# A change to a kernel

A Trainium2 kernel in Tile. Each change is traced through the code before it is run; then its result is given, and at the end why.

## The inputs

From the reference program:

~~~python
D_MODEL = 1024
BATCH = 1
SEQ = 1024
DEPTH = 2
N_MIXERS = 2
N_META = 16
POOL_WINDOWS = (2, 4, 8, 16)
N_POOL_GROUPS = len(POOL_WINDOWS)
POOL_GC = D_MODEL // N_POOL_GROUPS
HEAD_DIM = 64
N_HEADS = D_MODEL // (2 * HEAD_DIM)
V_DIM = 2 * HEAD_DIM
Q_BLOCK = 128
N_BUCKETS = 32
MAX_DISTANCE = 128
D_FF = ((8 * D_MODEL + 3 * 256 - 1) // (3 * 256)) * 256
N_POOL_LAYERS = (DEPTH + 1) // 2
N_ATTN_LAYERS = DEPTH // 2
RMS_EPS = 1e-6
NEG_INF = -1e30
kernel_name = "hybrid_pool_diffattn_swiglu"
_drawn_inputs = setup_inputs
def setup_inputs(seed: int = 0) -> dict:
    key = jax.random.key(seed)
    ks = jax.random.split(key, 20)
    f32 = jnp.float32
    nrm = lambda k, s, sc: jax.random.normal(k, s, f32) * sc
    D, F = D_MODEL, D_FF
    return {
        "x": nrm(ks[0], (BATCH, SEQ, D), 1.0),
        "meta_tokens": nrm(ks[1], (N_META, D), 1.0),
        "rel_bias": nrm(ks[2], (N_BUCKETS, N_HEADS), 0.5),
        "mix_norm_g": 1.0 + nrm(ks[3], (DEPTH, D), 0.05),
        "ffn_norm_g": 1.0 + nrm(ks[4], (DEPTH, D), 0.05),
        "pool_w": nrm(ks[5], (N_POOL_LAYERS, N_POOL_GROUPS, POOL_GC, POOL_GC), POOL_GC ** -0.5),
        "pool_scale": 1.0 + nrm(ks[6], (N_POOL_LAYERS, D), 0.1),
        "attn_w_qkv": nrm(ks[7], (N_ATTN_LAYERS, D, 3 * D), D ** -0.5),
        "attn_w_o": nrm(ks[8], (N_ATTN_LAYERS, D, D), D ** -0.5),
        "lambda_q1": nrm(ks[9], (N_ATTN_LAYERS, HEAD_DIM), 0.1),
        "lambda_k1": nrm(ks[10], (N_ATTN_LAYERS, HEAD_DIM), 0.1),
        "lambda_q2": nrm(ks[11], (N_ATTN_LAYERS, HEAD_DIM), 0.1),
        "lambda_k2": nrm(ks[12], (N_ATTN_LAYERS, HEAD_DIM), 0.1),
        "subln_g": 1.0 + nrm(ks[13], (N_ATTN_LAYERS, V_DIM), 0.05),
        "ffn_w_gate": nrm(ks[14], (DEPTH, D, F), D ** -0.5),
        "ffn_w_up": nrm(ks[15], (DEPTH, D, F), D ** -0.5),
        "ffn_w_down": nrm(ks[16], (DEPTH, F, D), F ** -0.5),
        "final_norm_g": 1.0 + nrm(ks[17], (D,), 0.05),
    }
def setup_inputs(seed=0):
    import zlib
    import numpy as np
    out = dict(_drawn_inputs(seed))
    spreads = {}
    factors = {}
    for name, (base, spread) in spreads.items():
        noise = np.random.default_rng([zlib.crc32(name.encode()), seed]).standard_normal(out[name].shape)
        drawn = base * np.exp(spread * noise) if base else spread * noise
        out[name] = __import__('jax').numpy.asarray(drawn.astype(out[name].dtype))
    for name, factor in factors.items():
        out[name] = (out[name] * factor).astype(out[name].dtype)
    return out
~~~

## The kernel

This version passes the check below. Parts that the changes do not touch are left out, as marked.

~~~python
import math
from contextlib import ExitStack, nullcontext
import numpy as np
import concourse.bass as bass
import concourse.tile as tile
from concourse import mybir
F32 = mybir.dt.float32
F32R = mybir.dt.float32r
AF = mybir.ActivationFunctionType
ALU = mybir.AluOpType
AX = mybir.AxisListType
P = 128
D = 1024
KT = D // P
N_META = 16
SEQ = 1024
L = SEQ + N_META
F = 2816
FT = F // P
NH = 8
HD = 64
WC = (348, 348, 344)
C0 = (0, 348, 696)
NCH = 3
WMAX = 348
XW = 384
HALO = 16
BANDW = P + HALO
# ... lines 29 to 35 stand in the diff
OUTS = ({0: 0, 2: 1, 4: 3, 6: 5, 7: 7}, PAIRS, PAIRS)
JOB = 6
NPRE = 3
EARLY = 4
HALF = 512
OFF1 = {1: 0, 2: 512, 0: 768}
W1 = {1: 512, 2: 256, 0: 256}
NT = 6
NRING = 5
PLAN = [1, 0, 1, 2, 1, 0, 2, 13]
PLANB = [4, 3, 2, 6, 0, 3, 2, 1]
PLAN6 = [1, 5, 1, 2, 1, 13, 1, 1]
PLAN6B = [3, 2, 0, 4, 0, 0, 3, 3]
PLAN7 = [3, 4, 1, 1, 0, 2, 10, 0]
PLAN7B = [8, 1, 4, 7, 0, 9, 1, 3]
KB = 116
NKB = 9
NBUCK = 32
# ... lines 54 to 59 left out
VCOLS = {"mix0": 0, "ffn0": 8, "mix1": 16, "ffn1": 24, "fin": 32, "pscale": 40, "subg": 48}
PACE = {1: (1, 0.75, 1, 1, 0.7), 2: (4, 1, 1, 1.5, 0.7)}
ORD = {getattr(mybir.EngineType, n) for n in ("PE","Activation","DVE","Pool",)}
def kblocks(n):
    return [(b, min(KB, L - b * KB)) for b in range(-(-n // KB))]
def drain(*gens):
    gens = list(gens)
    while gens:
        for g in list(gens):
            if next(g, gens) is gens:
                gens.remove(g)
def fill(gen, n):
    for _ in range(n):
        next(gen, None)
def weave(main, side):
    debt = 0.0
    for lead in side:
        debt += lead or 0.0
        while debt >= 1.0:
            next(main, None)
            debt -= 1.0
def seq(*gens):
    for g in gens:
        yield from g
class Trunk:
    def __init__(self, ctx, tc, ap):
        self.ctx, self.tc, self.nc, self.ap = ctx, tc, tc.nc, ap
        nc = self.nc
        self.const = ctx.enter_context(tc.tile_pool(name="const", bufs=1))
        self.xnp = ctx.enter_context(tc.tile_pool(name="xnp", bufs=6))
# ... lines 90 to 96 stand in the diff
        c = self.const
        self.ident = c.tile([P, P], F32, name="ident")
        self.ones = c.tile([P, P], F32, name="ones")
        self.vec = c.tile([P, 49], F32, name="vec")
        self.eps = c.tile([P, 1], F32, name="eps")
        self.flip = c.tile([P, P], F32, name="flip")
        nc.vector.memset(self.ones, 1.0)
        nc.vector.memset(self.eps, EPS)
        self.hs = None
        self.pre = {0: {"w": {}}}
    def gcol(self, nm, k):
        o = VCOLS[nm] + k
        return self.vec[:, o : o + 1]
    def psb(self, nm):
        return self.psB.tile([P, 512], F32, tag="b", name=nm)
    def psa(self, nm):
        return self.psA.tile([P, 2, 512], F32, tag="a", name=nm)
    def slot(self, i, dt, nm):
        return self.keep.tile([P, 3 * WMAX], dt, tag=f"d{i}", name=nm)
    def small(self, dt, nm):
        return self.keep.tile([P, WMAX], dt, tag="ah", bufs=7, name=nm)
    def fetch_w(self, src, pool, nm, tag, raw=None):
# ... lines 119 to 122 left out
    def split_w(self, raw, pool, nm, tag, eng=None, pieces=1):
# ... lines 124 to 128 left out
        else:
            wh = pool.tile([P, D], F32R, tag=f"{tag}h", name=f"{nm}_h")
            wl = pool.tile([P, D], F32R, tag=f"{tag}l", name=f"{nm}_l")
        nc.scalar.copy(wh, raw)
        step = D // pieces
        for o in range(0, D, step):
            sl = slice(o, o + step)
            eng.tensor_tensor(wl[:, sl], raw[:, sl], wh[:, sl].bitcast(F32), op=ALU.subtract)
        return wh, wl
    def load_w(self, src, pool, nm, tag, eng=None, pieces=1):
        return self.split_w(*self.fetch_w(src, pool, nm, tag), eng, pieces)
    def mm3(self, out, w, x, first, last, skip=False):
        nc = self.nc
        wh, wl = w
        xh, xl = x
        nc.tensor.matmul(out, wh, xh, start=first, stop=False, skip_group_check=skip)
        nc.tensor.matmul(out, wh, xl, start=False, stop=False, skip_group_check=skip)
        nc.tensor.matmul(out, wl, xh, start=False, stop=last, skip_group_check=skip)
# ... lines 147 to 153 stand in the diff
        late = []
        for k in range(KT):
            if ys:
                next(ys)
# ... lines 158 to 167 stand in the diff
                terms.append(sq)
            elif k:
                eng = nc.vector if (ys and k > LASTPOOL) or (w > WMAX and k % 2) else nc.gpsimd
                def add(eng=eng, acc=acc, x=(acc if n else prev), sq=sq):
                    eng.tensor_tensor(acc[:, :w], x[:, :w], sq[:, :w], op=ALU.add)
                if ys and eng is nc.vector:
                    late.append(add)
                else:
                    add()
                n = 1
            else:
                n = 0
            prev = sq
        for _ in range(lag):
            yield
        if ys:
# ... lines 184 to 190 stand in the diff
    def rstd_tail(self, out, terms, w, nm, wide=False, ps=None):
        nc = self.nc
        acc = terms[0]
        if wide:
            pair = self.psa(f"msr_{nm}")
# ... lines 196 to 209 stand in the diff
                src = st[:n, 2, c0:c1]
                nc.vector.tensor_reduce(src, ps[:n, : nt * ncol].rearrange("p (i j) -> p j i", j=ncol)[:, c0:c1, :], op=ALU.add, axis=AX.X)
            nc.scalar.activation(st[:n, 0, c0:c1], src, AF.Sqrt, bias=self.eps[:n], scale=1.0 / D)
            nc.vector.reciprocal(st[:n, 1, c0:c1], st[:n, 0, c0:c1])
        yield
# ... lines 215 to 220 stand in the diff
        out = {}
        drain(self.rstd_gen(out, h, a, b, nm, lag))
        return out[nm]
    def norm_gen(self, out, h, c, a, b, g, nm, lag=9, npool=3, acc=None, wide=False, ps=None):
        nc = self.nc
        w = b - a
        o = {}
        yield from self.rstd_gen(o, h, a, b, nm, lag, wide) if acc is None else self.rstd_tail(o, acc, w, nm, wide, ps)
        r = o[nm]
        yield
        xh = self.xnp.tile([P, KT, XW], F32R, tag="xx", name=f"xh_{nm}")
        xl = self.xnp.tile([P, KT, XW], F32R, tag="xx", name=f"xl_{nm}")
        for k in range(KT):
            t = self.tp.tile([P, WMAX], F32, tag="xt", bufs=3, name=f"xt_{nm}_{k}")
            nc.vector.scalar_tensor_tensor(t[:, :w], h[:, k, a:b], self.gcol(g, k), r[:, :w], op0=ALU.mult, op1=ALU.mult)
            nc.scalar.copy(xh[:, k, a:b], t[:, :w])
            eng = nc.gpsimd if (k % 2 == 1 and k // 2 < npool) else nc.vector
            eng.tensor_tensor(xl[:, k, a:b], t[:, :w], xh[:, k, a:b].bitcast(F32), op=ALU.subtract)
            yield
        out[c] = (xh, xl)
    def norm_split(self, h, c, a, b, g, nm, lag=9, npool=3):
        out = {}
        drain(self.norm_gen(out, h, c, a, b, g, nm, lag, npool))
        return out[c]
    def new_h(self, nm, cs=range(NCH)):
        pools = (self.keep, self.keep, self.hp2)
        return [pools[c].tile([P, KT, WMAX], F32, tag=f"h{c}", name=f"h{c}_{nm}") for c in cs]
    def open_ffn_pools(self, ctx):
        tc = self.tc
        self.fp = ctx.enter_context(tc.tile_pool(name="fp", bufs=7, reuse_waits="tile"))
        self.tp = ctx.enter_context(tc.tile_pool(name="tp", bufs=2, reuse_waits="tile"))
        self.hp2 = ctx.enter_context(tc.tile_pool(name="hp2", bufs=1, reuse_waits="tile"))
    def band_setup(self, mx, raw):
        nc = self.nc
        zero = self.tp.tile([P, WMAX], F32, tag="xt", bufs=3, name="zero")[:, :ZPAD]
# ... lines 256 to 263 left out
            g = slice(2 * j, 2 * j + 2)
            nc.vector.tensor_copy(body[:, g, :BANDW], raw[j][:, : 2 * BANDW].rearrange("p (g n) -> p g n", g=2))
        self.bt0 = []
        for g in range(4):
            d = raw[g // 2][:, 2 * BANDW + (g % 2) * HALO : 2 * BANDW + (g % 2) * HALO + HALO]
            nm = f"bt0_{g}"
            t = self.fp.tile([P, WMAX], F32R, tag="al", name=nm) if g % 2 else self.small(F32R, nm)
            nc.gpsimd.tensor_copy(t[:, HALO:256], body[:, g, HALO:256].bitcast(F32))
            nc.gpsimd.tensor_copy(t[:, :HALO], d)
            nc.gpsimd.tensor_tensor(self.bdl[:, g, :], d, t[:, :HALO].bitcast(F32), op=ALU.subtract)
            self.bt0.append(t)
    def tok_tile(self, c):
        n = WC[c] + (HALO if c else 0)
        return self.xnp.tile([P, 3, D], F32, tag="xx", name=f"tr_{c}"), [min(P, n - P * j) for j in range(3)]
    def tok_load(self, c, tok, order=(0, 1, 2)):
        nc, ap = self.nc, self.ap
        lead = HALO if c else 0
        xl, rows = tok
# ... lines 282 to 287 stand in the diff
        nc = self.nc
        xh = self.xnp.tile([P, 3, D], F32R, tag="xx", name=f"th_{c}")
        xl = self.xnp.tile([P, 3, D], F32R, tag="xx", name=f"tl_{c}")
        st = [self.tp.tile([P, 3], F32, tag="tst", bufs=6, name=f"tst_{c}_{j}") for j in range(3)]
        def stat(j):
            r = rows[j]
            nc.scalar.activation(xl[:r, j, :], raw[:r, j, :], AF.Square, accum_out=st[j][:r, 0:1])
            nc.scalar.activation(st[j][:r, 1:2], st[j][:r, 0:1], AF.Sqrt, bias=self.eps[:r], scale=1.0 / D)
            nc.vector.reciprocal(st[j][:r, 2:3], st[j][:r, 1:2])
        def hi(j, eng):
            r = rows[j]
            rs = st[j][:r, 2:3]
            src = raw[:r, j, :]
            if eng is nc.scalar:
                nc.scalar.activation(xh[:r, j, :], src, AF.Copy, scale=rs)
            else:
                eng.tensor_scalar(xh[:r, j, :], src, rs, None, op0=ALU.mult)
        def lo(j):
            r = rows[j]
            nc.vector.scalar_tensor_tensor(xl[:r, j, :], raw[:r, j, :], st[j][:r, 2:3], xh[:r, j, :].bitcast(F32), op0=ALU.mult, op1=ALU.subtract)
        return xh, xl, stat, hi, lo
    def pool_mm(self, c, ps, k, t, j, start, stop):
        xh, xl, rows = t
# ... lines 311 to 314 left out
        r = rows[j]
# ... lines 316 to 321 left out
        xh, xl, _ = t
        g, fs = k // 2, slice(k * P, k * P + P)
        self.nc.tensor.matmul(ps[:, :HALO], xh[:, 0, fs], self.bdl[:, g, :], start=False, stop=False)
    def pool_split(self, c, ps, ks, pp):
        nc = self.nc
        w = WC[c]
        for k in ks:
            ph = self.small(F32R, f"ph_{c}_{k}")
            nc.scalar.activation(ph[:, :w], ps[k][:, :w], AF.Copy, scale=self.gcol("mix0", k))
            pl = self.fp.tile([P, WMAX], F32R, tag="al", name=f"pl_{c}_{k}")
            pp[k] = ph[:, :w], pl[:, :w]
        for k in ks:
            ph, pl = pp[k]
            nc.vector.scalar_tensor_tensor(pl, ps[k][:, :w], self.gcol("mix0", k), ph.bitcast(F32), op0=ALU.mult, op1=ALU.subtract)
    def pool_out(self, c, m, pp, pw):
# ... lines 337 to 340 left out
        for kk in range(2):
            ww = [t[:, (m // 2) % 2, kk, (m % 2) * P : (m % 2) * P + P] for t in wv]
            self.mm3(ps[:, :w], ww, pp[kk], kk == 0, kk == 1)
        self.nc.vector.scalar_tensor_tensor(h[:, m, :w], ps[:, :w], self.gcol("pscale", m), h[:, m, :w], op0=ALU.mult, op1=ALU.add)
    def start(self, mx, tok, raw_band, pw, pre, nxt, load_rest):
        nc = self.nc
        w = WC[0]
        h = self.hs[0]
        rows = tok[1]
        xh, xl, stat, hi, lo = self.tok_tools(0, *tok)
        t = (xh, xl, rows)
        th1, tl1, stat1, hi1, lo1 = self.tok_tools(1, *nxt)
        self.band_setup(mx, raw_band)
        dm = self.psb("warm")
        for _ in range(NWARM):
            nc.tensor.matmul(dm[:, :P], self.ones, self.ones, start=True, stop=True)
        stat(1)
        hi(1, nc.vector)
# ... lines 359 to 366 stand in the diff
        done = {"gu": {}, "d": {}}
        def gate_up(f, i):
            done["gu"].setdefault(f, []).append(self.split_w(*pre["gu"][f][0][i], nc.gpsimd))
        ps = [self.psb(f"pl_0_{k}") for k in range(4)]
        for i in range(2):
            p2 = self.psa(f"pl_0_{4 + 2 * i}")
            ps += [p2[:, 0, :], p2[:, 1, :]]
        for j in (1, 0, 2):
            jobs = [list(self.pool_mm(0, ps[k], k, t, j, j == 1, j == 2)) for k in range(KT)]
            for i in range(2):
                for k in range(KT):
                    jobs[k][i]()
            if j == 0:
                for k in range(KT):
                    self.pool_edge(ps[k], k, t)
        acc = self.tp.tile([P, WMAX], F32, tag="acc", bufs=3, name="acc_f00")
        terms = [acc]
        pp, sqs = {}, {}
# ... lines 385 to 389 left out
        def square(g):
            for m in (2 * g, 2 * g + 1):
                sq = sqs[m] = self.tp.tile([P, WMAX], F32, tag="sq", bufs=4, name=f"sq_f00_{m}")
                nc.scalar.activation(sq[:, :w], h[:, m, :w], AF.Square)
                if m > NPRE:
                    if m % 2:
                        nc.vector.tensor_tensor(sq[:, :w], sqs[m - 1][:, :w], sq[:, :w], op=ALU.add)
                        terms.append(sq)
                elif m:
                    nc.gpsimd.tensor_tensor(acc[:, :w], (acc if m > 1 else sqs[0])[:, :w], sq[:, :w], op=ALU.add)
        def pl1(ks, j, start, stop):
            for k in ks:
                for mm in self.pool_mm(1, ps1[k], k, t1, j, start, stop):
# ... lines 403 to 406 left out
        def norm():
            ng.append(self.norm_gen(out, h, 0, 0, w, "ffn0", "f00", acc=terms, ps=ms[0]))
            next(ng[0])
        t1 = (th1, tl1, nxt[1])
# ... lines 411 to 415 left out
        steps = {
            "s0": lambda: split(0, 1), "s2": lambda: split(2, 3), "s4": lambda: split(4, 5), "s6": lambda: split(6, 7),
            "m0": lambda: mixed(0), "m1": lambda: mixed(1), "m2": lambda: mixed(2), "m3": lambda: mixed(3),
            "q0": lambda: square(0), "q1": lambda: square(1), "q2": lambda: square(2), "q3": lambda: square(3),
            "t0": lambda: stat1(0), "t1": lambda: stat1(1), "t2": lambda: stat1(2),
            "h0": lambda: hi1(0, V), "h1": lambda: hi1(1, V), "h2": lambda: hi1(2, V),
            "l0": lambda: lo1(0), "l1": lambda: lo1(1), "l2": lambda: lo1(2),
            "g00": lambda: gate_up(0, 0), "g01": lambda: gate_up(0, 1), "g10": lambda: gate_up(1, 0), "g11": lambda: gate_up(1, 1),
            "o": open_banks, "p1": lambda: pl1(ps1, 1, True, False), "p0": lambda: pl1(ps1, 0, False, False), "p2": lambda: pl1(ps1, 2, False, True),
            "a0": lambda: sums(0), "a1": lambda: sums(1), "a2": lambda: sums(2),
            "n": norm, "r": lambda: next(ng[0]), "x": load_rest,
        }
        for nm in START.split():
            steps[nm]()
        ng = ng[0]
        drain(ng)
# ... lines 432 to 434 left out
        return pw, out[0], t1, ps1
    def mix_gen(self, c, tok, pw, terms, lead, rate, given):
        nc = self.nc
        acc = terms[0]
# ... lines 439 to 452 left out
        def square(g):
            for m in (2 * g, 2 * g + 1):
                sq = self.tp.tile([P, WMAX], F32, tag="sq", bufs=4, name=f"sq_f0{c}_{m}")
                nc.scalar.activation(sq[:, :w], h[:, m, :w], AF.Square)
                if m > 5:
                    terms.append(sq)
                elif m:
                    nc.gpsimd.tensor_tensor(acc[:, :w], (acc if m > 1 else pp["sq"])[:, :w], sq[:, :w], op=ALU.add)
                pp["sq"] = sq
# ... lines 462 to 473 left out
    def ffn(self, l, xn, rng, done, head=None, hook=None, tailhook=None, nf=2, pre=None, begin=None, cs=range(NCH)):
# ... lines 475 to 477 left out
        def phase_a(f, c, g, u, by_k=False):
# ... lines 479 to 488 left out
            st = self.tp.tile([P, WMAX], F32, tag="silu", bufs=3, name=f"s_{l}_{f}_{c}")
            nc.scalar.activation(st[:, :w], ps[:, 0, :w], AF.Silu)
            at = st
            nc.vector.tensor_tensor(at[:, :w], ps[:, 1, :w], st[:, :w], op=ALU.mult)
            ah = self.small(F32R, f"ah_{l}_{f}_{c}")
            al = self.fp.tile([P, WMAX], F32R, tag="al", name=f"al_{l}_{f}_{c}")
# ... lines 495 to 515 left out
        for j, fs in enumerate(chunks):
# ... lines 517 to 522 left out
            if first:
# ... lines 524 to 528 left out
                if True:
                    for n, c in enumerate(cs):
                        main = seq(*[phase_a(f, c, *ws[f], True) for f in fs], phase_b(j, fs, c))
                        if head and n + 1 < NCH:
                            weave(main, head(n + 1))
                        drain(main)
                if hook:
                    hook()
            elif j == 1:
                self.nd = 0
                tw = self.twist0(xn)
                run = seq(*[phase_a(f, c, *ws[f]) for c in (1, 0, 2) for f in fs])
                while not next(tw):
                    fill(run, 3)
                while not next(tw):
                    fill(run, 2)
                drain(run)
            elif last:
                drain(self.down0(j - 1, acts), tw)
                for f in fs:
                    load_d(f)
                aa = [seq(*[phase_a(f, c, *ws[f]) for f in fs]) for c in cs]
                drain(seq(aa[0], aa[1], phase_b(j, fs, cs[0])))
                drain(seq(phase_b(j, fs, cs[1], range(HOLD)), aa[2], phase_b(j, fs, cs[1], range(HOLD, KT))), done(cs[0]))
                tailhook(1)
                drain(phase_b(j, fs, cs[2]), done(cs[1]))
                tailhook(0)
                drain(done(cs[2]))
                tailhook(2)
            else:
                sg = {}
                drain(self.gate0(j, xn, sg))
                drain(self.down0(j - 1, acts))
                drain(self.up0(j, xn, sg, acts))
# ... lines 563 to 568 left out
    def unit0(self, src, nm):
        t = self.ring0(nm)
        hi, lo = t[:, :HALF], t[:, HALF:]
# ... lines 572 to 577 left out
    def t0(self, nm):
        tags = ("silu", "sq", "acc", "xt", "sq", "silu", "acc", "xt", "sq", "silu", "acc", "xt", "sq")
        self.nt0 = getattr(self, "nt0", -1) + 1
        tag = tags[self.nt0 % len(tags)]
        return self.tp.tile([P, WMAX], F32, tag=tag, bufs=4 if tag == "sq" else 3, name=nm)
    def twist0(self, xn):
        V = self.nc.vector
        rows = [self.slot(i, F32R, f"tw_{i}") for i in range(8)]
        def row(i):
            return rows[i // 3][:, i % 3 * WMAX : i % 3 * WMAX + WMAX]
        T = self.T0 = {(n, hl, k): row((n - 1) * 8 + hl * 4 + k) for n in (1, 2, 3) for hl in range(2) for k in range(4)}
        for k in range(4):
            for hl in range(2):
                T[4, hl, k] = xn[1][hl][:, k, :WMAX]
        def part(j, i, k):
            return [xn[j][hl][:, 4 * i + k, :WMAX].bitcast(F32) for hl in range(2)]
        def pair(n, k):
            return [T[n, hl, k] for hl in range(2)]
        def diff(nm, a, b, op=ALU.subtract):
            d, e = self.t0(f"{nm}d"), self.t0(f"{nm}e")
# ... lines 598 to 601 left out
        def more(nm, a, b, op):
            d = self.t0(f"{nm}d")
# ... lines 604 to 606 left out
        for k in range(4):
# ... lines 608 to 611 left out
            t2 = more(f"u2_{k}", b11, t3, ALU.add)
            self.split(t2, *pair(2, k))
            yield
            t1 = diff(f"u1_{k}", b12, b11)
            self.split(t1, *pair(1, k))
# ... lines 617 to 627 left out
    def wino0(self, p, nm, src, xn, use):
        nc, ap = self.nc, self.ap
        V, G = nc.vector, nc.gpsimd
        held = {}
        def hold(i, j, b):
            t = held[i, j] = self.t0(f"c{nm}0_{p}_{i}{j}")
# ... lines 634 to 639 left out
        A = {(i + 1, k + 1): raw[i][:, k * HALF : k * HALF + HALF] for i in range(2) for k in range(2)}
        w2 = WC[2]
        xw = self.psa(f"xw_{nm}0_{p}")
        X, W = (xw[:, i, :WMAX] for i in range(2))
# ... lines 644 to 663 left out
        Y = bank("y0")[:, :WMAX]
# ... lines 665 to 681 left out
        Z = bank("z0")[:, :WMAX]
# ... lines 683 to 689 left out
    def gate0(self, p, xn, s):
        def use(i, j, t):
            if j == 2:
                d = self.t0(f"s2_{p}_{i}")[:, : WC[2]]
# ... lines 694 to 697 left out
        yield from self.wino0(p, "g", "gate", xn, use)
    def up0(self, p, xn, s, acts):
        nc = self.nc
        def use(i, j, t):
            d = s.pop((i, j)) if j == 2 else t
            nc.vector.tensor_tensor(d, t, d if j == 2 else s.pop((i, j)), op=ALU.mult)
            ah = self.small(F32R, f"ah0_{p}_{i}_{j}")[:, : WC[j]]
            al = self.fp.tile([P, WMAX], F32R, tag="al", name=f"al0_{p}_{i}_{j}")[:, : WC[j]]
            self.split(d, ah, al)
            acts[2 * p + i, j] = (ah, al)
        yield from self.wino0(p, "u", "up", xn, use)
    def down0(self, p, acts):
# ... lines 710 to 712 left out
        for q in range(2):
            u = [self.unit0(raw[i][:, q * HALF : q * HALF + HALF], f"d0_{p}_{q}{i}") for i in range(2)]
# ... lines 715 to 724 left out
    def setup_bias(self):
# ... lines 726 to 730 left out
        with tc.tile_pool(name="su", bufs=1) as su:
# ... lines 732 to 744 left out
            pr = su.tile([P, 2, HD], F32, name="pr")
            nc.vector.tensor_tensor(pr[:, 0, :], lv[:, 0, :], lv[:, 1, :], op=ALU.mult)
            nc.vector.tensor_tensor(pr[:, 1, :], lv[:, 2, :], lv[:, 3, :], op=ALU.mult)
            sm = su.tile([P, 2], F32, name="sm")
            nc.vector.tensor_reduce(sm, pr, op=ALU.add, axis=AX.X)
# ... lines 750 to 752 left out
            nc.vector.tensor_scalar(self.subg, self.gcol("subg", 0), 1.0 - LAMBDA_INIT, None, op0=ALU.mult)
# ... lines 754 to 762 left out
    def attn_prep(self, h):
        s = self.pre.pop(h, {"w": {}})
        pl = self.ap_pool
        def new(i, n):
            nm = f"qk{i}_{h}"
            t = pl.tile([P, L], F32R, tag=f"qk{i}", name=nm) if h % 2 else self.slot(i, F32R, nm)
            return t[:, :n]
        for m in range(2):
            s["qs", m] = new(m, SEQ)
            s["kd", m] = new(2 + m, L)
        s["kl"] = new(6, L)
        c = 1 - h % 2
        v = self.keep.tile([P, KT, WMAX], F32R, tag=f"h{c}", name=f"vhl_{h}").rearrange("p k n -> p (k n)")
        s["vhl"] = v[:KB, : NKB * 2 * P].rearrange("p (b n) -> p b n", n=2 * P)
# ... lines 777 to 780 left out
    def proj_step(self, h, s, xn, step):
# ... lines 782 to 797 left out
        if wi == 0:
            o -= N_META
            sc = HD ** -0.5
            for m in range(2):
# ... lines 802 to 804 left out
                nc.vector.scalar_tensor_tensor(q[oth, o : o + w], ps[own, :w], sc, q[own, o : o + w].bitcast(F32), op0=ALU.mult, op1=ALU.subtract)
# ... lines 806 to 820 left out
    def v_split(self, h, s, c):
# ... lines 822 to 824 left out
        for i, (kb, rows) in enumerate(kblocks(L)[3 * c : 3 * c + 3]):
            nc.tensor.transpose(pt[:rows, i, :], vt[:, i * KB : i * KB + rows], self.ident)
        full = 3 if c < 2 else 2
        parts = [(0, full, KB)] + ([(2, 3, L - 8 * KB)] if c == 2 else [])
        for i0, i1, rows in parts:
            vh = s["vhl"][:rows, 3 * c + i0 : 3 * c + i1, 0:P]
            vl = s["vhl"][:rows, 3 * c + i0 : 3 * c + i1, P : 2 * P]
            nc.scalar.copy(vh, pt[:rows, i0:i1, :])
            nc.vector.tensor_tensor(vl, pt[:rows, i0:i1, :], vh.bitcast(F32), op=ALU.subtract)
# ... lines 834 to 843 left out
    def scores(self, h, s, i):
# ... lines 845 to 863 left out
        def score(out, m, ka, kb, low):
            if low:
                nc.tensor.matmul(out, qz[m], s["kl"][:, ka:kb], start=False, stop=True)
            else:
                nc.tensor.matmul(out, s["qs", m][:, qsl], s["kd", m][:, ka:kb], start=True, stop=False)
# ... lines 869 to 881 left out
        if nseg == 1:
            tail = t[:, :, w - bw : w]
            nc.vector.tensor_tensor(tail, tail, bias.unsqueeze(1).to_broadcast([P, 2, bw]), op=ALU.add)
            nc.vector.tensor_reduce(negm, t[:, :, :w], op=ALU.max, axis=AX.X, negate=True)
        for m in (1, 0):
            nm = negm[:, m : m + 1]
            if nseg == 2:
                tail = main[m][:, nseg - 1, w - bw : w]
                nc.vector.tensor_tensor(tail, tail, bias, op=ALU.add)
# ... lines 891 to 900 left out
            if k0:
                s2 = self.sp.tile([P, 1], F32, tag="s2", bufs=2, name=f"s2_{h}_{m}")
                nc.scalar.activation(e[:, :k0], ovf[m], AF.Exp, bias=nm, accum_out=s2)
                nc.vector.tensor_tensor(sm, sm, s2, op=ALU.add)
            nc.vector.reciprocal(rs[:, m : m + 1], sm)
            if m:
                nc.vector.tensor_tensor(rs[:, 1:2], rs[:, 1:2], self.lam, op=ALU.mult)
                nc.gpsimd.tensor_scalar(e[:, :n], e[:, :n], rs[:, 1:2], 1.0, op0=ALU.mult, op1=ALU.mult)
            E[m] = e
        nc.vector.scalar_tensor_tensor(E[0][:, :n], E[0][:, :n], rs[:, 0:1], E[1][:, :n], op0=ALU.mult, op1=ALU.subtract)
        nb = -(-n // KB)
        end = min(nb * KB, L)
# ... lines 913 to 915 left out
    def flip_a(self, h, i, a):
# ... lines 917 to 919 left out
        ah = self.ap_pool.tile([KB, NKB, P], F32R, tag="ath", bufs=1, name=f"ath_{h}_{i}")
        al = self.ap_pool.tile([KB, NKB, P], F32R, tag="atl", bufs=1, name=f"atl_{h}_{i}")
        for b0 in range(0, len(bl), 4):
            grp = bl[b0 : b0 + 4]
            pt = self.psb(f"at_{h}_{i}_{b0}").rearrange("p (b n) -> p b n", n=P)
            for j, (kb, rows) in enumerate(grp):
                nc.tensor.transpose(pt[:rows, j, :], a[:, kb * KB : kb * KB + rows], self.ident)
            rows = grp[0][1]
            assert all(r == rows for _, r in grp)
            hv = ah[:rows, b0 : b0 + len(grp), :]
            nc.scalar.copy(hv, pt[:rows, : len(grp), :])
            nc.vector.tensor_tensor(al[:rows, b0 : b0 + len(grp), :], pt[:rows, : len(grp), :], hv.bitcast(F32), op=ALU.subtract)
        return ah, al
    def attend(self, h, s, i, aa, o8, ssq):
# ... lines 934 to 938 left out
        def full(j):
            kb, rows = bl[j]
            nc.tensor.matmul(po[:, : 2 * P], ah[:rows, kb, :], s["vhl"][:rows, kb, :], start=j == 0, stop=j == nl)
        for j in range(nl):
            full(j)
        for kb, rows in bl:
            nc.tensor.matmul(po[:, :P], al[:rows, kb, :], s["vhl"][:rows, kb, :P], start=False, stop=False)
# ... lines 946 to 950 left out
    def finish_head(self, h, o8, ssq):
# ... lines 952 to 956 left out
        nc.gpsimd.tensor_tensor(o8, o8, r8.unsqueeze(2).to_broadcast([P, 8, P]), op=ALU.mult)
        return o8
    def store_head(self, h, o8, ox, rng):
        nc = self.nc
        for j in range(2):
# ... lines 962 to 970 left out
            for p0, p1, hv, lv in pieces:
                src = pt[:, p0 - lo : p1 - lo]
                nc.scalar.activation(hv, src, AF.Copy, scale=self.subg)
                nc.vector.scalar_tensor_tensor(lv, src, self.subg, hv.bitcast(F32), op0=ALU.mult, op1=ALU.subtract)
# ... lines 975 to 982 left out
    def part8(self, t, hl, k):
        o = k * HALF if k < 6 else (2 * hl + k - 6) * HALF
        return (t[0][hl] if k < 6 else t[1][0])[:, o : o + HALF]
    def load_ox(self, j, t, h0, h1):
        lo = HALF * j
        for hl in range(2):
            for a, b in ((h0, min(h1, 6)), (max(h0, 6), h1)):
                if a < b:
                    src = self.odram[a:b, hl, :, lo : lo + HALF].rearrange("h p n -> p h n")
                    o = a * HALF if a < 6 else (2 * hl + a - 6) * HALF
                    dst = t[0][hl] if a < 6 else t[1][0]
                    self.nc.sync.dma_start(dst[:, o : o + (b - a) * HALF].rearrange("p (h n) -> p h n", n=HALF).bitcast(F32), src)
    def wo_early_gen(self, oxs, ws):
        nc = self.nc
        q = HALF // 2
# ... lines 998 to 1015 left out
    def attention(self, xn, rng):
        tc = self.tc
        self.odram = tc.dram_tile((NH, 2, P, SEQ), F32, name="odram")
        with tc.tile_pool(name="att", bufs=1, reuse_waits="tile") as apool, tc.tile_pool(name="att_s", bufs=4, reuse_waits="tile") as sp:
# ... lines 1020 to 1035 left out
            for h in range(NH):
                nxt = None
                if h + 1 < NH:
# ... lines 1039 to 1042 left out
                    plan = PLAN
                    after = PLANB
                    if h == NH - 2:
# ... lines 1046 to 1048 left out
                        plan, after = PLAN6, PLAN6B
                    filler = self.proj_gen(h + 1, nxt, xn, order)
                    if h == NH - 2:
                        filler = seq(filler, self.wo_early_gen(ox, ws))
                else:
                    plan, after = PLAN7, PLAN7B
                o8 = apool.tile([P, 8, P], F32, tag="o8", bufs=2, name=f"o8_{h}")
                ssq = sp.tile([P, 8], F32, tag="ssq", bufs=2, name=f"ssq_{h}")
                for i in range(8):
                    n = plan[i]
# ... lines 1059 to 1134 left out
    def tt(self, nm, dt=F32):
        return self.tmp.tile([P, HALF], dt, tag="t", name=nm)
    def norm_half(self, j, g, nm, out):
# ... lines 1138 to 1140 left out
        for k in range(KT):
            sq = self.tt(f"sq_{nm}_{k}")
            nc.scalar.activation(sq, h[:, k, :], AF.Square)
            if k % 4 == 0:
                accs.append(sq)
            else:
                eng = nc.vector if k > 3 else nc.gpsimd
                eng.tensor_tensor(accs[-1], accs[-1], sq, op=ALU.add)
# ... lines 1149 to 1157 left out
        pr = self.psb(f"mr_{nm}")
        for i in range(4):
            nc.tensor.matmul(pr[:, i * P : i * P + P], st[:, 1, i : i + 1].to_broadcast([P, P]), self.ident, start=True, stop=True)
        r = self.tt(f"r_{nm}")
        nc.scalar.copy(r, pr)
# ... lines 1163 to 1166 left out
        for k in range(KT):
            t = self.tt(f"xt_{nm}_{k}")
            nc.vector.scalar_tensor_tensor(t, h[:, k, :], self.gcol(g, k), r, op0=ALU.mult, op1=ALU.mult)
# ... lines 1170 to 1174 left out
    def split(self, src, hi, lo, eng=None):
        self.nc.scalar.copy(hi, src)
        (eng or self.nc.vector).tensor_tensor(lo, src, hi.bitcast(F32), op=ALU.subtract)
    def unit(self, src, nm, pool=None, tag="u", eng=None, f2=False):
        t = (pool or self.ring).tile([P, 2, HALF], F32R, tag=tag, name=nm)
        hi, lo = t[:, 0, :], t[:, 1, :]
# ... lines 1181 to 1190 left out
    def twist_gen(self, x):
# ... lines 1192 to 1195 left out
        def diff(nm, a, b, op=ALU.subtract, eng=V):
# ... lines 1197 to 1206 left out
        tq = {(n, hl): self.tq.tile([P, 4, HALF], F32R, tag=f"T{n}{hl}", name=f"T{n}{hl}") for n, hl in ((3, 1), (2, 0), (2, 1), (1, 0), (1, 1))}
        self.T = {}
        for k in range(4):
# ... lines 1210 to 1212 left out
            o = (4 + k % 2) * HALF
            self.T[3, 0, k] = x[k // 2][1][0][:, o : o + HALF]
        def pair(n, k):
            return [self.T[n, hl, k] for hl in range(2)]
        for k in range(4):
# ... lines 1218 to 1221 left out
            t2 = more(f"t2_{k}", b11, t3)
            self.split(t2, *pair(2, k))
            yield
            t1 = diff(f"t1_{k}", b12, b11)
            self.split(t1, *pair(1, k))
# ... lines 1227 to 1236 left out
    def acts1(self, ps, f, lo, w, s, ah, al):
# ... lines 1238 to 1240 left out
        nc.vector.tensor_tensor(st[:, :w], ps[:, 1, :w], st[:, :w], op=ALU.mult)
        self.split(st[:, :w], ah[:, s, lo : lo + w], al[:, s, lo : lo + w])
    def plain_up(self, f, x, lo, w, gu, s, a):
        j, o = divmod(lo, HALF)
# ... lines 1245 to 1252 left out
    def gu_units(self, f, nm, late=None):
        ap = self.ap
        raw = self.raw2([ap["gate"][FT + f], ap["up"][FT + f]], f"raw_{nm}")
        return [[self.unit(raw[:, g, i * HALF : i * HALF + HALF], f"{nm}_{g}{i}", *((late, f"e{g}{i}") if late and g + i else ())) for i in range(2)] for g in range(2)]
    def wino(self, p, nm, src, x, use):
        nc, ap = self.nc, self.ap
        V, G = nc.vector, nc.gpsimd
        held = {}
        def hold(i, j, b):
            if nm == "u" and i == j == 1:
                t = self.actp.tile([P, HALF], F32, tag="ex", name=f"c{nm}_{p}_{i}{j}")
# ... lines 1264 to 1272 left out
        A = {(i + 1, k + 1): raw[:, i, k * HALF : k * HALF + HALF] for i in range(2) for k in range(2)}
# ... lines 1274 to 1315 left out
    def new_a(self, p):
        return [self.actp.tile([P, 2, 2 * HALF], F32R, tag=f"a{i}", name=f"a{i}_{p}") for i in "hl"]
    def gate_gen(self, p, x, s):
# ... lines 1319 to 1321 left out
        yield from self.wino(p, "g", "gate", x, use)
    def up_gen(self, p, x, s, a):
        def use(i, j, t):
            self.nc.vector.tensor_tensor(t, t, s.pop((i, j)), op=ALU.mult)
            self.split(t, *(v[:, i, j * HALF : j * HALF + HALF] for v in a))
        yield from self.wino(p, "u", "up", x, use)
# ... lines 1328 to 1338 left out
    def down_gen(self, p, a):
        raw = self.down_raw(p)
        for q in range(4):
            u = self.down_unit(p, raw, q)
            for e in range(2):
                m = 2 * q + e
                for lo in (0, HALF):
                    ps = self.psb(f"yd_{p}_{m}_{lo}")
                    self.down_mm(ps, u, e, a, lo, HALF, (0, 1), True, True)
                    self.down_add(m, lo, HALF, ps)
                yield
    def down_chunk(self, p, us, a, lo, w):
        for m in range(KT):
            ps = self.psb(f"yd_{p}_{m}_{lo}")[:, :w]
            self.down_mm(ps, us[m // 2], m % 2, a, lo, w, (0, 1), True, True)
            self.down_add(m, lo, w, ps)
            yield
    def down_last(self, p, us, a, lo, w):
        ps = [self.psa(f"yd_{p}_0_{lo}")[:, 0, :w]] + [self.psb(f"yd_{p}_{m}_{lo}")[:, :w] for m in range(1, 5)]
        for m in range(5):
            self.down_mm(ps[m], us[m // 2], m % 2, a, lo, w, (0,), True, False)
        yield a[0][:, 1, lo:]
        for m in range(KT):
            if m > 4:
                ps.append(self.psb(f"yd_{p}_{m}_{lo}")[:, :w])
                self.down_mm(ps[m], us[m // 2], m % 2, a, lo, w, (0,), True, False)
            self.down_mm(ps[m], us[m // 2], m % 2, a, lo, w, (1,), False, True)
            self.down_add(m, lo, w, ps[m])
            yield
    def final_rstd(self, c, ro, ys=None, extra=None):
# ... lines 1369 to 1375 stand in the diff
            yield
    def final_out(self, c, ro, pk=()):
        nc, ap = self.nc, self.ap
# ... lines 1379 to 1390 stand in the diff
            yield
    def layer1(self, ox, ws, part):
        nc, tc, ap = self.nc, self.tc, self.ap
        NP = FT // 2
        with ExitStack() as right, ExitStack() as left:
            with tc.using_default_side("right"):
                hp = right.enter_context(tc.tile_pool(name="hp", bufs=1, reuse_waits="tile"))
                self.tmp = right.enter_context(tc.tile_pool(name="tmp", bufs=NT, reuse_waits="tile"))
            self.H = H = hp.tile([P, KT, 2 * HALF], F32, name="H")
            self.hh = [H[:, :, j * HALF : j * HALF + HALF] for j in range(2)]
            for j in range(2):
                nc.sync.dma_start(self.hh[j], self.hdram[:, :, N_META + j * HALF : N_META + j * HALF + HALF])
            x = {}
            wr = []
            for i in range(2):
                t = self.keep.tile([P, KT, WMAX], F32R, tag=f"h{i}", name=f"wor_{i}").rearrange("p k n -> p (k n)")
                raw = self.wp.tile([P, D], F32, tag="raw", bufs=2, name=f"raw_wor_{i}")
                nc.sync.dma_start(raw, ap["wo2"][i])
# ... lines 1409 to 1412 left out
            drain(self.wo_last(ox[0], wr))
            n0 = self.norm_half(0, "ffn1", "f10", x)
            drain(self.wo_gen(list(range(4, KT)) + list(range(4)), ox[1], ws, part), n0)
# ... lines 1416 to 1419 left out
            self.z = [self.actp.tile([P, HALF], F32, tag=f"z{i}", name=f"z{i}") for i in range(4)]
# ... lines 1421 to 1423 left out
            def plain(j, f):
                if f not in gu:
                    gu[f] = self.gu_units(f, f"c{f}{j}")
                yield from self.plain_up(f, x, j * HALF, HALF, gu[f], f % 2, a)
            def paced(gen, side, step):
                for n, _ in enumerate(gen):
                    if n % step == step - 1 and side:
                        if next(side[0], True):
                            side.clear()
            drain(seq(plain(0, 0), plain(0, 1)), n1)
# ... lines 1434 to 1436 left out
            tw = self.twist_gen(x)
            paced(seq(plain(1, 1), plain(1, 0)), [tw], 4)
            paced(self.down_gen(0, a), [tw], 2)
            a = self.new_a(1)
            one = [tw]
            paced(seq(plain(1, 2), plain(1, 3)), one, 4)
            while one and not next(tw):
                pass
            del gu[2]
            paced(seq(plain(0, 3), plain(0, 2)), [tw], 3)
            for p in range(2, NP - 1):
                s = {}
                drain(self.gate_gen(p, x, s))
                drain(self.down_gen(p - 1, a))
                a = self.new_a(p)
                drain(self.up_gen(p, x, s, a))
            p = NP - 1
            drain(tw)
# ... lines 1455 to 1461 stand in the diff
            down = self.down_gen(p - 1, prev)
            drain(aa(0, 1))
            drain(down)
            drain(aa(0, 2))
            drain(aa(0, 0))
            gu[1] = self.gu_units(2 * p + 1, "e1", late)
            raw = self.down_raw(p)
            us = [self.down_unit(p, raw, q, late, f"d{q}") for q in range(4)]
            drain(aa(1, 1))
            drain(self.down_chunk(p, us, a, OFF1[1], W1[1]))
            ro = {}
            drain(seq(aa(1, 2), self.down_chunk(p, us, a, OFF1[2], W1[2])), self.final_rstd(1, ro))
# ... lines 1474 to 1484 stand in the diff
    def run(self):
        nc, tc, ap = self.nc, self.tc, self.ap
        full = [(0, w) for w in WC]
        tail = [(N_META, WC[0]), (0, WC[1]), (0, WC[2])]
        self.hdram = hdram = tc.dram_tile((P, KT, L), F32, name="hdram")
        with ExitStack() as fctx:
            self.open_ffn_pools(fctx)
            self.hs = self.new_h("0", (0,))
            def load_x(c):
                src = ap["x"][:, KT * C0[c] : KT * (C0[c] + WC[c])].rearrange("p (k n) -> p k n", k=KT)
                for k0 in (0, 4):
                    nc.sync.dma_start(self.hs[c][:, k0 : k0 + 4, : WC[c]], src[:, k0 : k0 + 4, :])
            warm = self.warm = self.const.tile([P, 1], F32, name="warm")
            nc.scalar.activation(warm, self.eps, AF.Sqrt)
            mctx = ExitStack()
            mx = mctx.enter_context(tc.tile_pool(name="mx", bufs=1, reuse_waits="tile"))
            nc.sync.dma_start(self.vec, ap["vecs"])
            tok = {0: self.tok_tile(0)}
            self.tok_load(0, tok[0], (1,))
            raw_band = []
            for j in range(2):
                t = self.tp.tile([P, WMAX], F32, tag="silu", bufs=3, name=f"raw_band{j}")
# ... lines 1507 to 1541 left out
            def head(c):
                w = WC[c]
                acc = self.tp.tile([P, WMAX], F32, tag="acc", bufs=3, name=f"acc_f0{c}")
                terms = [acc]
# ... lines 1546 to 1558 left out
                for n, _ in enumerate(self.norm_gen(xn0, self.hs[c], c, 0, w, "ffn0", f"f0{c}", acc=terms)):
# ... lines 1560 to 1563 left out
            def done(c):
                yield from self.norm_gen(xn1, self.hs[c], c, 0, WC[c], "mix1", f"m1{c}", wide=c > 0)
# ... lines 1566 to 1569 left out
        ox, ws, part = self.attention(xn1, tail)
# ... lines 1571 to 1606 left out
def kernel(**inputs):
    import concourse.bacc as _bacc
    from concourse.bass_utils import run_bass_kernel_spmd as _run
# ... lines 1610 to 1614 left out
    xt = xtok.T.reshape(KT, P, L).transpose(1, 0, 2)
# ... lines 1616 to 1648 left out
~~~

## The check

Each version is built for the chip and then run in the instruction-level simulator with its race detector on. The run must end, and the outputs must be finite and agree with the reference within bounds. A version can fail by a data race, a semaphore race, a deadlock, NaN or inf, wrong values, a read of memory that it has not written, or a refusal by the build. The simulator fills memory that was never written with NaN and refuses most reads of bytes that still belong to an earlier tile. Tile gives a tile its slot at its first write; tiles of one tag take their slots in the order in which the code first writes them, while other ready work may be reordered; a deadlock over slots is found when the kernel is built. The race detector takes semaphore waits and drains, with what follows from them, as order. Queue order serves between TensorE's matmuls and transposes, except in the row-tile case below; on another engine it does not order a compute instruction's write after an earlier compute instruction's read, whatever the distance. It also counts as data races, when nothing orders them, two engines on one PSUM bank and 32-partition quadrant, reads included; two matmuls from different row tiles of one tiling mode into one bank and quadrant; and two Pool instructions in which different Q7 cores both read or both write the same 16 partitions, the cores being counted from each operand's start partition. A wait on an engine's compute instruction covers its earlier compute instructions. Most reads of SBUF or PSUM bytes last written under another tensor's name are refused, padding included.

## Change 1, to the kernel above

~~~diff
--- before.py
+++ after.py
@@ -29,7 +29,7 @@
 ZPAD = 164
 NWARM = 12
 HOLD = 5
-START = "s0 s2 m0 s4 t1 m1 h1 g00 q0 s6 l1 t0 q1 g01 m2 h0 m3 o p1 a0 q2 q3 a1 a2 l0 p0 t2 n g10 g11 x h2 r l2 p2"
+START = "s0 s2 m0 s4 t1 m1 h1 g00 q0 s6 l1 t0 q1 g01 m2 m3 o p1 a0 q2 q3 h0 a1 a2 l0 p0 t2 n g10 g11 x h2 r l2 p2"
 FINLAG = (0, 14, 7)
 LASTPOOL = 3
 PAIRS = {1: 0, 3: 2, 5: 4, 7: 6}
@@ -90,7 +90,7 @@
         self.wk = ctx.enter_context(ExitStack())
         self.wp = self.wk.enter_context(tc.tile_pool(name="wp", bufs=4))
         self.keep = self.wk.enter_context(tc.tile_pool(name="keep", bufs=1))
-        self.tw = WMAX
+        self.tw, self.nacc, self.nsq = WMAX, 3, 4
         self.nd = 0
         self.psA = ctx.enter_context(tc.tile_pool(name="psA", bufs=2, space=bass.MemoryType.PSUM))
         self.psB = ctx.enter_context(tc.tile_pool(name="psB", bufs=4, space=bass.MemoryType.PSUM))
@@ -147,7 +147,7 @@
     def rstd_gen(self, out, h, a, b, nm, lag=9, wide=False, ys=None, extra=None):
         nc = self.nc
         w = b - a
-        acc = self.tp.tile([P, self.tw], F32, tag="acc", bufs=3, name=f"acc_{nm}")
+        acc = self.tp.tile([P, self.tw], F32, tag="acc", bufs=self.nacc, name=f"acc_{nm}")
         terms = [acc]
         if ys:
             nc.scalar.activation(self.warm, next(ys)[:, 0:1].bitcast(F32), AF.Sqrt, bias=self.eps, scale=0.0)
@@ -158,10 +158,10 @@
                 next(extra)
                 if late:
                     late.pop()()
-            sq = self.tp.tile([P, self.tw], F32, tag="sq", bufs=4, name=f"sq_{nm}_{k}")
+            sq = self.tp.tile([P, self.tw], F32, tag="sq", bufs=self.nsq, name=f"sq_{nm}_{k}")
             nc.scalar.activation(sq[:, :w], h[:, k, a:b], AF.Square)
             if ys and k == LASTPOOL + 1:
-                acc = self.tp.tile([P, self.tw], F32, tag="acc", bufs=3, name=f"acc2_{nm}")
+                acc = self.tp.tile([P, self.tw], F32, tag="acc", bufs=self.nacc, name=f"acc2_{nm}")
                 terms.append(acc)
                 n = 0
             elif ys and k == KT - 1:
@@ -184,7 +184,8 @@
             drain(extra)
         yield from self.rstd_tail(out, terms, w, nm, wide)
     def stat_mm(self, ps, t, w, i):
-        blk = [(j, min(KB, w - j)) for j in range(0, w, KB)]
+        kb = KB if w % P else P
+        blk = [(j, min(kb, w - j)) for j in range(0, w, kb)]
         for j, (o, n) in enumerate(blk):
             c = i * len(blk) + j
             self.nc.tensor.matmul(ps[:n, c : c + 1], t[:, o : o + n], self.ones[:, 0:1], start=True, stop=True)
@@ -196,14 +197,15 @@
         given = ps is not None
         if not given:
             ps = pair[:, 0, :] if wide else self.psb(f"ms_{nm}")
-        blk = [(j, min(KB, w - j)) for j in range(0, w, KB)]
+        kb = KB if w % P else P
+        blk = [(j, min(kb, w - j)) for j in range(0, w, kb)]
         ncol, nt = len(blk), len(terms)
         rows = min(n for _, n in blk)
         st = self.tp.tile([P, 3, 5], F32, tag="st", bufs=2, name=f"st_{nm}")
         for i, t in enumerate(terms):
             if not given:
                 self.stat_mm(ps, t, w, i)
-        parts = [(0, ncol, KB)] if rows == KB else [(0, ncol - 1, KB), (ncol - 1, ncol, rows)]
+        parts = [(0, ncol, kb)] if rows == kb else [(0, ncol - 1, kb), (ncol - 1, ncol, rows)]
         for c0, c1, n in parts:
             src = ps[:n, c0:c1]
             if nt > 1:
@@ -215,6 +217,8 @@
         pr = pair[:, 1, :] if wide else self.psb(f"mr_{nm}")
         for j, (o, n) in enumerate(blk):
             nc.tensor.matmul(pr[:, o : o + n], st[:n, 1, j : j + 1].to_broadcast([n, P]), self.ident[:n, :n], start=True, stop=True)
+        if nm == "fin0":
+            out[nm, "p"] = pr
         nc.scalar.copy(acc[:, :w], pr[:, :w])
         out[nm] = acc
     def rstd(self, h, a, b, nm, lag=0):
@@ -282,6 +286,7 @@
         for j in order:
             r = rows[j]
             t0 = C0[c] - lead + P * j
+            r = min(-(-r // 16) * 16, L - t0)
             nc.sync.dma_start(xl[:r, j, :], ap["xtok"][t0 : t0 + r])
         return xl, rows
     def tok_tools(self, c, raw, rows):
@@ -359,8 +364,8 @@
         lo(1)
         stat(0)
         hi(0, nc.vector)
+        lo(0)
         stat(2)
-        lo(0)
         hi(2, nc.scalar)
         lo(2)
         pw = [self.split_w(*x, nc.gpsimd) for x in pw]
@@ -1369,7 +1374,7 @@
         nc = self.nc
         w, o = W1[c], OFF1[c]
         h = self.H[:, :, o : o + w]
-        for _ in self.rstd_gen(ro, h, 0, w, f"fin{c}", FINLAG[c], c == 1, ys, extra):
+        for _ in self.rstd_gen(ro, h, 0, w, f"fin{c}", FINLAG[c], c > 0, ys, extra):
             if ys:
                 for k in (1, 4, 6):
                     nc.scalar.activation(h[:, k, :], h[:, k, :], AF.Copy, scale=self.gcol("fin", k))
@@ -1379,12 +1384,13 @@
         w, o = W1[c], OFF1[c]
         h = self.H[:, :, o : o + w]
         r = ro[f"fin{c}"]
+        rv = ro.get((f"fin{c}", "p"), r)
         for k in range(KT):
             hk = h[:, k, :]
             if k in pk:
                 nc.gpsimd.tensor_tensor(hk, hk, r[:, :w], op=ALU.mult)
             else:
-                nc.vector.scalar_tensor_tensor(hk, hk, self.gcol("fin", k), r[:, :w], op0=ALU.mult, op1=ALU.mult)
+                nc.vector.scalar_tensor_tensor(hk, hk, self.gcol("fin", k), rv[:, :w], op0=ALU.mult, op1=ALU.mult)
             if k in OUTS[c]:
                 k0 = OUTS[c][k]
                 nc.sync.dma_start(ap["out"].rearrange("(k p) n -> p k n", p=P)[:, k0 : k + 1, o : o + w], h[:, k0 : k + 1, :])
@@ -1455,7 +1461,7 @@
             tqx.close()
             late = left.enter_context(tc.tile_pool(name="late", bufs=1, reuse_waits="tile"))
             self.tp = left.enter_context(tc.tile_pool(name="tpl", bufs=2, reuse_waits="tile"))
-            self.tw = HALF
+            self.tw, self.nacc, self.nsq = HALF, 4, 3
             prev, a = a, self.new_a(p)
             gu = [self.gu_units(2 * p, "e0"), None]
             aa = lambda s, c: self.plain_up(2 * p + s, x, OFF1[c], W1[c], gu[s], s, a)
@@ -1474,11 +1480,22 @@
             o1 = self.final_out(1, ro)
             tail = self.final_rstd(2, ro)
             for n, _ in enumerate(aa(1, 0)):
-                next(tail, None)
+                if n < 6:
+                    next(tail)
                 if n % 2:
                     next(o1)
-            drain(tail)
-            extra = seq(o1, self.final_out(2, ro))
+            o2 = self.final_out(2, ro)
+            def plan():
+                next(tail)
+                next(tail)
+                yield
+                next(o1)
+                yield
+                next(tail, None)
+                yield
+                yield from o1
+                yield from o2
+            extra = plan()
             with tc.manual_schedule(engines=ORD):
                 drain(self.final_rstd(0, ro, self.down_last(p, us, a, OFF1[0], W1[0]), extra))
                 drain(self.final_out(0, ro, (1, 4, 6)))
~~~

### Trace

1. Hunks in order.
 - `START`: `h0` moves from after `m2` to after `q3`.
 - `self.nacc, self.nsq` = 3, 4 at first; used as `bufs` of tags `acc` and `sq` in `rstd_gen`.
 - `stat_mm` and `rstd_tail`: block size `kb` is 128 when w divides by 128, else 116; `parts` follows.
 - For `fin0`, `out[nm, "p"] = pr` exposes a psB tile.
 - `tok_load`: row count rounded to 16, capped at `L - t0`.
 - `start`: `lo(0)` before `stat(2)`.
 - `final_rstd`: wide for c = 2 too, so psA instead of psB.
 - `final_out`: the DVE operand becomes `rv`, PSUM for c = 0.
 - `layer1`: tpl counts 4 acc, 3 sq.
 - `fin2`'s end and the outputs move into `plan()` inside the manual schedule.

2. `h0` is `hi1(0, V)`: it writes `th1[:, 0]` from the raw tile and `st[0][:, 2:3]`. The writer of that statistic is `t0`, still earlier. Its readers in `START` are `l0` (`lo` reads `xh[:r, j, :]`) and `p0`. New order: t0 … q3 h0 a1 a2 l0 p0. `p1` uses j = 1, fed by `h1` and `l1`, both before it. Does the move shift a first write of a tag? `th1` is first written by `h1`, earlier still, so the `xx` order stays. The body of `pool_mm` is left out, but its j argument selects `rows[j]`. Nothing breaks here.

3. `lo(0)` reads `raw[:, 0]`, `st[0]`, `xh[:, 0]`, and overwrites `xl[:, 0]`, the dump of `stat(0)`. `stat(0)` and `hi(0)` precede it. `stat(2)` touches index 2 and its own `st` tile. Independent.

4. Token rows.
 - c = 0: n = 348, rows 128, 128, 92; last r = 96, t0 = 256, DRAM rows 256 to 351.
 - c = 1: n = 364, last 108 becomes 112, t0 = 348 - 16 + 256 = 588, up to 699.
 - c = 2: n = 360, last 104 would become 112, t0 = 936, L - t0 = 104, so 104.

 The destination has 128 partitions, so all fit. `xtok.T.reshape(KT, P, L)` shows L source rows. The returned `rows` keeps the old values, so the extra partitions are written and never read. They carry finite inputs anyway.

5. Block size. w = 348 and 344 leave remainders mod 128, hence 116 as before; the sums given in `ps=ms[0]` with w = 348 use the same rule on both sides. w = 512: offsets 0, 128, 256, 384, ncol 4, rows 128, parts `[(0, 4, 128)]`. w = 256: two blocks. Matmul shapes are stationary [128,128] and moving [128,1], then broadcast [128,128] against `ident[:128,:128]`. `st` holds 5 columns; 4 are used. For `fin0`, three terms give 6 PSUM columns, c = 2i + j, and the rearrange with j = 2 sums over i. All read cells are written.

6. sq with three slots, under the manual schedule for `fin0`. Squares 0 to 3: the Pool adds at k = 1, 2, 3 are issued at once, since `LASTPOOL = 3`. sq4 takes sq1's slot, read by the k = 1 add. sq5 takes sq2's. Its add is put in `late`. At k = 6 `late.pop()()` issues acc2 = sq4 + sq5 before sq6 is written, and sq6 takes sq3's slot. At k = 7 the add of sq6 is popped, then sq7 takes sq4's slot, whose reader is the DVE add issued at k = 6. So ACT waits on an already earlier DVE instruction: no cycle. The default-argument closure captures the right `x` and `sq`. sq7 becomes a term. Without `ys`, the adds follow immediately, and three slots suffice.

7. acc: acc_fin1, acc_fin2, acc_fin0, acc2_fin0 make four tiles; there are four slots. acc2's first write comes at k = 6, and no wait for a slot is needed. Space is even: one 2 KiB slot moves from sq to acc.

8. Yield count of `tail`. The k loop has no yield without `ys`; all eight squares and adds run on the first next. Lag 7 gives 7 yields, then one in `rstd_tail`: 8 before exhaustion. The aa loop takes six if `plain_up` yields at least six times. `plan` takes the seventh, then the eighth (stat matmuls, Sqrt, reciprocal), and later `next(tail, None)` runs the broadcast and stores `ro["fin2"]`. `final_out` is a generator, so its lookup of `ro["fin2"]` occurs at its first next, after that. The body of `plain_up` is left out; too few trips would lose the key, and sixteen or more would exhaust `o1`. With eight trips, `o1` has been advanced 4 times, `plan` takes a fifth, and three remain. `plan` yields 3 + 3 + 8 = 14, enough for the eight bare `next(extra)` calls, and `drain(extra)` takes the rest.

9. PSUM slots: does `fin2`'s end deadlock against `down_last`? `down_last` holds four psB tiles for m = 1 to 4 and one psA tile for m = 0. A psB request by `fin2` at k = 0 would have to wait on m = 1, whose second half comes later on PE. But `c > 0` makes it wide: `pair` comes from psA. psA has two slots, one for yd_0 and one left by the last aa tile. At k = 0 `next(ys)` has already issued yd_0's finish and `down_add`. The pair therefore gets a slot with only earlier readers to wait on. Bank 0 of the pair holds sums, bank 1 the broadcast. m = 5 at k = 5 takes m = 1's psB slot after its add at k = 1. No cycle.

10. Order in the block: k = 0 stat matmul, Sqrt, reciprocal; k = 1 one `o1` output; k = 2 broadcast matmul and copy; k = 3 to 5 `o1`; k = 6, 7 `o2`. Each consumer is issued after its producer. `o2` touches H columns 512 to 767, `fin0` 768 to 1023: disjoint.

11. `rv` for c = 0 is `pr`, the psB tile "mr_fin0", written by two matmuls over columns 0 to 255. `scalar_tensor_tensor` then has one SBUF and one PSUM tensor input, and the gain is a pointer scalar; the Trainium skill's PSUM page permits one PSUM tensor input on VectorE. The Pool branch keeps `r`, in SBUF, so GpSimd never meets PSUM. Does `nc.scalar.copy(acc, pr)` collide with the DVE reads of the same bank? Read against read from two engines is a collision by that page, but both name one tile, and Tile serialises any same-bank pair of two engines within a tensor. `pool_split` has the same pattern, ACT then DVE on `ps[k]`. No later psB tile is requested, so `pr` is not recycled. Values equal the copied ones.

12. Weighing. No certain fault was found. The unseen trip count of `plain_up` is the main remaining risk. The riskiest new access is the DVE read of `pr` beside the ACT copy, closed by Tile's bank tracking on one tile; next is the psA pair, closed by `c > 0`. The forecast is a pass.

Verdict before the run: it passes the check (chance of passing: 87 in 100).

### Result

The version passed the check.

## Why change 1 passed

A near version deadlocked:

~~~text
DeadlockException: Deadlock detected!
Tile ms_fin2_19814 (needed by I-19816, InstMatmult from kernel.py::191) is waiting for a slot of tag 'b' of pool 'psB' (bufs=4); all of that tag's slots are held by yd_10_1_768_19790, yd_10_2_768_19791, yd_10_3_768_19792, yd_10_4_768_19793.
If the tiles on a line above must be live at the same time, raise bufs= for their tag or give some of them another tag.
  line 1662, in kernel: with tile.TileContext(nc, schedule_with_timeline_sim=True) as tc, ExitStack() as ctx:
~~~

From that version to this one:

~~~diff
--- before.py
+++ after.py
@@ -1375,5 +1375,5 @@
         w, o = W1[c], OFF1[c]
         h = self.H[:, :, o : o + w]
-        for _ in self.rstd_gen(ro, h, 0, w, f"fin{c}", FINLAG[c], c == 1, ys, extra):
+        for _ in self.rstd_gen(ro, h, 0, w, f"fin{c}", FINLAG[c], c > 0, ys, extra):
             if ys:
                 for k in (1, 4, 6):
~~~

The most fragile place is the tail of `fin2`. `plan()` now runs it inside the manual schedule: the sums at the first `next(extra)` of `fin0`, the broadcast at the third. By then `down_last` has opened `yd` tiles 1 to 4 in psB with `start` matmuls. Their second halves and `down_add` come only at later `next(ys)` calls.

With `c == 1`, `wide` is false for c = 2, so `self.psb(f"ms_{nm}")` asks for a fifth tile of tag `b`, which has four slots. The near version's message says exactly this: `ms_fin2` waits while `yd_10_1_768` to `yd_10_4_768` hold all four. The second-half matmul and the `down_add` that would free the first come later in the written order.

`c > 0` makes `fin2` wide, so its sums and its broadcast use the two banks of one psA `pair`. psA has two slots. One belonged to the last `aa` tile, and `yd_0`, the only psA tile of `down_last`, is already finished and added at k = 0. So the pair waits only on earlier work.

`fin0` stays in psB, but its sums and broadcast are requested after all eight outputs are added. The deciding rule is the slot count in the code, confirmed by the message.

The trace in hindsight. The forecast was right. Step 9 decided it: it asked whether a psB request by `fin2` at k = 0 would wait on m = 1, and closed that with `c > 0`, which is what the near version's message shows. The recounts hold: 8 yields of `tail`, 14 of `plan` if `plain_up` yields eight times, rows 96, 112 and 104, and three `sq` slots with sq6 in sq3's place. Step 8 rested on the left-out body of `plain_up`, whose trip count is still not printed; the pass shows only that `ro["fin2"]` existed when read and that no bare `next` ran out. Step 2 rested on the left-out body of `pool_mm`. The pass settles for the simulator the doubt over the ACT and DVE reads of `pr`; it settles nothing about the chip.

To carry over. When a tail that allocates PSUM is moved between the opening and the closing matmuls of accumulations, count the open tiles of its tag at that point in the fixed order, and check that some slot's last user is already issued.
